# A change to a kernel

A Trainium2 kernel in raw Bass. Each change is traced through the code before it is run; then its result is given, and at the end why.

## The inputs

From the reference program:

~~~python
D_MODEL = 1024
BATCH = 1
SEQ = 256
DEPTH = 1
MIX_WIDTH = D_MODEL
SGU_GROUPS = 4
SGU_CH = D_MODEL // 8
SGU_WIDTH = SGU_GROUPS * SGU_CH
CHUNK = 128
DIFF_HEADS = 4
DIFF_QK_DIM = D_MODEL // 16
DIFF_V_DIM = 2 * DIFF_QK_DIM
DIFF_QK_WIDTH = DIFF_HEADS * 2 * DIFF_QK_DIM
DIFF_WIDTH = DIFF_HEADS * DIFF_V_DIM
Q_BLOCK = 128
IN_WIDTH = 2 * SGU_WIDTH + 2 * DIFF_QK_WIDTH + DIFF_WIDTH
MEM_LEN = 256
MEM_HEADS = 4
MEM_HEAD_DIM = D_MODEL // MEM_HEADS
MEM_WIDTH = MEM_HEADS * MEM_HEAD_DIM
N_GROUPS = 4
EXPERTS_PER_GROUP = 8
N_EXPERTS = N_GROUPS * EXPERTS_PER_GROUP
TOP_K = 2
D_EXPERT = D_MODEL // 2
EXPERT_BLOCK = 128
RMS_EPS = 1e-6
LN_EPS = 1e-5
N_MIXERS = 2
ATT_HEADS = 8
ATT_HEAD_DIM = D_MODEL // ATT_HEADS
MOBA_BLOCK = 256
MOBA_TOPK = 3
MOBA_QUERY_CHUNK = 32
MLSTM_HEADS = 8
MLSTM_DV = D_MODEL // MLSTM_HEADS
MLSTM_DQK = MLSTM_DV // 2
MLSTM_CHUNK = 64
GATE_SOFTCAP = 15.0
D_FF = 4 * D_MODEL
N_ATTN_LAYERS = (DEPTH + N_MIXERS - 1) // N_MIXERS
def setup_inputs(seed=0):
    out = dict(first_inputs(seed))
    for name, value in second_inputs(seed + 1).items():
        if name != "x":
            out[name + "_2"] = value
    return out
def setup_inputs(seed=0):
    import zlib
    import numpy as np
    out = dict(_drawn_inputs(seed))
    spreads = {}
    factors = {'sgu_ln_b': 3.914,
     'lambda_k1': 4.558,
     'lambda_q2': 4.616,
     'norm_xq': 2.844,
     'norm_mem': 3.618,
     'b_router_group': 50.016,
     'b_router_expert': 30.916,
     'norm_ffn': 3.055}
    for name, (base, spread) in spreads.items():
        noise = np.random.default_rng([zlib.crc32(name.encode()), seed]).standard_normal(out[name].shape)
        drawn = base * np.exp(spread * noise) if base else spread * noise
        out[name] = __import__('jax').numpy.asarray(drawn.astype(out[name].dtype))
    for name, factor in factors.items():
        out[name] = (out[name] * factor).astype(out[name].dtype)
    return out
~~~

## The kernel

This version passes the check below. Parts that the changes do not touch are left out, as marked.

~~~python
import math
import concourse.bass as bass
from concourse import mybir
F32 = mybir.dt.float32
I32 = mybir.dt.int32
F32R = mybir.dt.float32r
BF16 = mybir.dt.bfloat16
ALU = mybir.AluOpType
ACT = mybir.ActivationFunctionType
AX = mybir.AxisListType.X
P = 128
PIECE = 4096
UNIT = PIECE // 2
RING = 9
SLOTS = 64
TILE = 8192
# ... lines 17 to 28 left out
    def at(self, key):
        return self.sem, self.value[key]
# ... lines 31 to 78 left out
class Handoffs:
    AHEAD = 3
    def __init__(self, nc, prefix):
        names = ("onehot", "route", "piece", "xT_even", "xT_odd", "turned", "routeT", "gate_up_first", "gate_up", "silu", "hidden",
# ... lines 83 to 86 left out
    def at(self, name, experts):
        return self.sems[name], experts + self.AHEAD
# ... lines 89 to 94 left out
s2a s2b t0 q1
# ... lines 96 to 109 left out
pT00@4 pT01@5 pT10@6 pT11@7 +v0.0 +v0.1 -v0.0 -v0.1 q0 r1 k0 q1 s0 s1 k1 q2 t0 t1 s2 s3 k2 a0 a1
# ... lines 111 to 115 left out
def build_program(nc, a, out):
    _, S, D = a["x"].shape
    NH = S // P
# ... lines 119 to 126 left out
    NE = a["b_router_expert"].shape[1]
# ... lines 128 to 135 left out
    JT = P // SLOTS
    NR = NG + NE
    ROOT_D = float(D) ** -0.5
    assert ROOT_D == 2.0 ** -5
    PE, DVE, SC, POOL, SP = nc.tensor, nc.vector, nc.scalar, nc.gpsimd, nc.sync
    at = -(-nc.sbuf_base // 32) * 32
    ring = nc.alloc_sbuf_tensor("ring", [P, RING * PIECE], F32)
    arena = [nc.alloc_sbuf_tensor(f"arena{i}", [P, 2048], F32) for i in range(7)]
# ... lines 144 to 155 left out
    iota = nc.alloc_sbuf_tensor("iota", [P, P], F32)
# ... lines 157 to 178 left out
    lanes2, parts2 = pieces(3, 4, 5, 6), weight_parts("w2", slot_at(0), slot_at(0) + 2 * TILE)
    parts2.append([rounded(f"w2_{part}2", UNIT, slot_at(7) + k * TILE) for k, part in enumerate(("high", "low"))])
# ... lines 181 to 188 left out
    first = {
        "v.0": half_rows(w_z, 1, 0), "v.1": half_rows(w_z, 1, 1), "u0": columns(w_z, 0), "u1": columns(w_z, 1),
        "q0": columns(w_z, 4), "k0": columns(w_z, 6), "val.0": half_rows(w_z, 4, 0), "val.1": half_rows(w_z, 4, 1),
        "q1": columns(w_z, 5), "k1": columns(w_z, 7), "km0": columns(w_kv, 0), "km1": columns(w_kv, 1),
# ... lines 193 to 200 left out
    second = {
        "v0.0": half_rows(w_qkv, 4, 0), "v0.1": half_rows(w_qkv, 4, 1), "q0": columns(w_qkv, 0),
        "k0": columns(w_qkv, 4), "q1": columns(w_qkv, 1), "k1": columns(w_qkv, 5), "q2": columns(w_qkv, 2),
# ... lines 204 to 211 left out
    order1, order2 = list(first), list(second)
    w_first, w_second = a["w_gate_up_first"], a["w_gate_up_second"]
    def buffers(order, alone, three_from=None):
        of, before, held, turn, turns = {}, {}, {}, 0, (0, 1)
# ... lines 216 to 222 left out
    buffer1, buffer2 = buffers(order1, {"om3": "qm3"}, "km0"), buffers(order2, {"o3": None})
# ... lines 224 to 226 left out
    lane2_sem = [nc.alloc_semaphore(f"second_lane{i}") for i in range(len(lanes2))]
# ... lines 228 to 234 left out
    high2 = Count(nc, "second_high", order2)
    split2 = Count(nc, "second_split", order2)
    unit2 = Count(nc, "second_multiplied", order2)
    closed2 = Count(nc, "second_first_bank", [f"{t}.{h}.0" for t in "oy" for h in range(2)])
    early2 = Count(nc, "second_tokens0", [u for u in order2 if u[0] in "voy"])
    bank1 = Banks(nc, FIRST_BANKS, "first_")
    consts = Count(nc, "constants", ("zero", "ones", "half", "ident", "dist", "alibi", "iota", "tri1", "tri", "rank"))
# ... lines 242 to 272 left out
    gate_mm = Count(nc, "sgu_multiplied", (0, 1))
    sgu_high = Count(nc, "sgu_high", (0, 1))
# ... lines 275 to 323 left out
    MSCALE = float(MHD) ** -0.5
# ... lines 325 to 366 left out
        PE.matmul(o, lh, rh, start=start, stop=False, skip_group_check=True)
        PE.matmul(o, lh, rl, start=False, stop=False, skip_group_check=True)
        return PE.matmul(o, ll, rh, start=False, stop=stop, skip_group_check=True)
# ... lines 370 to 412 left out
    def round_high(u, order, lanes, lane_sem, parts, buffer, high, unit):
        n = order.index(u)
        SC.wait_ge(lane_sem[n % len(lanes)], 16 * (n // len(lanes) + 1))
        if buffer[1][u]:
            SC.wait_ge(*unit.at(buffer[1][u]))
        SC.activation(parts[buffer[0][u]][0][:, :], lanes[n % len(lanes)], ACT.Copy).then_inc(*high.inc(u))
# ... lines 419 to 433 left out
        SC.activation(dump, src, ACT.Square, scale=ROOT_D, accum_out=s).then_inc(*squares.inc(name))
# ... lines 435 to 437 left out
    def take_low(u, order, lanes, parts, buffer, high, split):
        n = order.index(u)
        DVE.wait_ge(*high.at(u))
        p = parts[buffer[0][u]]
        DVE.tensor_tensor(p[1][:, :], lanes[n % len(lanes)], p[0][:, :].bitcast(F32), ALU.subtract).then_inc(*split.inc(u))
    def turned_lows(plan, tag, h, dst, gain, count_tag=None, groups=(0, 1)):
        high, low = dst
# ... lines 445 to 453 left out
    def mean_and_scale(tag, h, dst, src):
        name, r = f"{tag}{h}", stat(tag, h)
        DVE.wait_ge(*squares.at(name))
        DVE.tensor_scalar(r, r, RMS_EPS, None, ALU.add).then_inc(*meansq.inc(name))
# ... lines 458 to 509 left out
    def first_gpsimd():
# ... lines 511 to 516 left out
        POOL.iota(alibi[:, :], pattern=[[1, S]], base=-P, channel_multiplier=-1,
# ... lines 518 to 521 left out
        POOL.iota(iota[:, :].rearrange("p (j s) -> p j s", j=JT), pattern=[[0, JT], [1, SLOTS]], base=1,
                  channel_multiplier=0, allow_small_or_imprecise_dtypes=True).then_inc(*consts.inc("iota"))
# ... lines 524 to 528 left out
        for n in range(NH):
# ... lines 530 to 534 left out
            POOL.tensor_tensor(v[:, n, :], v[:, n, :], bc[:, 512:1024], ALU.add).then_inc(*vgain.inc(n))
# ... lines 536 to 547 left out
        POOL.iota(rank, pattern=[[-1, NE]], base=NE, channel_multiplier=0,
# ... lines 549 to 551 left out
    def first_tensor():
# ... lines 553 to 596 left out
        def gating():
            PE.wait_ge(*vgain.at(1))
            PE.wait_ge(*masked.at("sguw"))
            for n in range(NH):
# ... lines 601 to 605 left out
                last.then_inc(*gate_mm.inc(n))
# ... lines 607 to 686 left out
        f("q1", hT)
# ... lines 688 to 783 left out
    def first_scalar():
        def high(u):
            round_high(u, order1, lanes1, lane1_sem, parts1, buffer1, high1, unit1)
# ... lines 787 to 797 left out
            SC.wait_ge(*unit1.at(u))
            evacuate(bank1, u, dst, scale, func)
        def diff_exp(u):
            h, qb = divmod(u, NH)
            nk = (qb + 1) * P
            sc = scratch(u).rearrange("p (i k) -> p i k", i=2)[:, :, 0:nk]
            st = stats(u)
            SC.wait_ge(*negmax.at(f"d{u}"))
            for i in range(2):
                last = SC.activation(sc[:, i, :], sc[:, i, :], ACT.Exp, bias=st[:, 2 + i:3 + i],
                                     accum_out=st[:, 4 + i:5 + i])
            last.then_inc(*exped.inc(f"d{u}"))
        def diff_turn_out(u):
            qb = u % NH
            SC.wait_ge(*probs_turned.at(f"d{u}"))
            SC.activation(scratch(u)[:, 256:256 + (qb + 1) * P], banks[bank1.bank[f"t{u}"]][:, 0:(qb + 1) * P],
                          ACT.Copy).then_inc(*bank1.inc(f"t{u}"))
        def o_copy(qb):
            SC.wait_ge(*applied.at(f"d{6 + qb}"))
            SC.activation(o_sb[qb].rearrange("p h n -> p (h n)"), banks[bank1.bank[f"O{qb}"]][:, :],
                          ACT.Copy).then_inc(*o_copied.inc(qb))
        def mem_exp(h):
            sc = scratch(h).rearrange("p (q k) -> p q k", q=NH)
            s_ps = banks[bank1.bank[f"ms{h}"]][:, :].rearrange("p (q k) -> p q k", q=NH)
            st = stats(h)
            SC.wait_ge(*negmax.at(f"m{h}"))
            for qb in range(NH):
                last = SC.activation(sc[:, qb, :], s_ps[:, qb, :], ACT.Exp, bias=st[:, 2 + qb:3 + qb], scale=MSCALE,
                                     accum_out=st[:, 4 + qb:5 + qb])
            last.then_inc(*bank1.inc(f"ms{h}"))
        def mem_turn_out(h):
            SC.wait_ge(*probs_turned.at(f"m{h}"))
            evacuate(bank1, f"mt{h}", scratch(h))
        def mem_out(h):
            SC.wait_ge(*applied.at(f"m{h}"))
            SC.activation(flat(omT[0][:, 2 * h:2 * h + 2, :]), banks[bank1.bank[f"mo{h}"]][:, :],
                          ACT.Copy).then_inc(*head_high.inc(f"m{h}"))
        SC.dma_start(gains[:, G_MIX, :], a["norm_mix"]).then_inc(*loads.inc("gain_mix"))
        SC.wait_ge(*consts.at("ones"))
        SC.activation(small[:, 120:121], ones[:, 0:1], ACT.Square).then_inc(*own_s.inc())
        SC.wait_ge(*loads.after("gain_mix", 1))
        turned_highs(bank1, "hT", 0, hT[0], G_MIX, groups=(0,))
        turned_highs(bank1, "hT", 1, hT[0], G_MIX, groups=(0,))
        rows_high("v.0")
        turned_highs(bank1, "hT", 0, hT[0], G_MIX, groups=(1,))
        turned_highs(bank1, "hT", 1, hT[0], G_MIX, groups=(1,))
        rows_high("v.1")
        high("u0")
        for h in range(NH):
            SC.wait_ge(*loads.after(f"x{h}", 1))
            square_sum(X[:, h, :], XN[:, h, :], f"h{h}", stat("h", h))
        for h in range(NH):
            SC.wait_ge(*loads.after(f"mem{h}", 1))
            square_sum(memX[:, h, :], arena[4][:, 1024 * h:1024 * (h + 1)], f"mem{h}", stat("mem", h))
        high("u1")
        for h in range(NH):
            scale_half("mem", h, memX, memX)
        for h, whole in ((0, early1), (1, unit1)):
            SC.wait_ge(*whole.at("v.1"))
            SC.wait_ge(*rstd.at(f"h{h}"))
            evacuate(bank1, f"v.{h}", v[:, h, :], stat("h", h), ACT.Gelu)
        high("q0")
        SC.wait_ge(*turned.at("rh"))
        evacuate_part(bank1, "rh", row_h)
        u_gelus("u0", flat(uT[:, 0:2, :]))
        high("k0")
        u_gelus("u1", flat(uT[:, 2:4, :]))
        SC.wait_ge(*loads.after("gain_mem", 1))
        turned_highs(bank1, "memT", 1, memT[0], G_MEM)
        turned_highs(bank1, "memT", 0, memT[0], G_MEM)
        high("val.0")
        SC.wait_ge(*lam_done.at("sums"))
        SC.activation(lam[:, 2:4], lam[:, 0:2], ACT.Exp).then_inc(*lam_exp.inc("exp"))
        SC.wait_ge(*turned.at("sguw"))
        evacuate(bank1, "sguw", flat(sgu_wT))
        high("val.1")
# ... lines 874 to 879 stand in the diff
        high("k1")
        diff_turn_out(0)
        diff_exp(2)
        SC.wait_ge(*vgain.at(1))
        high("km0")
        diff_turn_out(1)
        diff_exp(3)
        high("km1")
        SC.wait_ge(*mixed.at(1))
        for i in range(3):
            diff_turn_out(2 + i)
            diff_exp(4 + i)
            high(order1[12 + i])
            feature_out(f"km{i}", flat(kmT[:, 2 * i:2 * i + 2, :]))
        diff_turn_out(5)
        diff_exp(7)
        high("km3")
        diff_turn_out(6)
        high("out2")
        diff_turn_out(7)
        o_copy(0)
        o_copy(1)
        high("out3")
        SC.wait_ge(*lam_done.at("subln"))
        for qb in range(NH):
            if qb == 1:
                feature_out("km3", flat(kmT[:, 6:8, :]))
                high("vm0.0")
            SC.wait_ge(*turned.at(f"oT{qb}"))
            SC.activation(mixedT[0][:, 4:8, qb * P:(qb + 1) * P],
                          banks[bank1.bank[f"oT{qb}"]][:, :].rearrange("p (h t) -> p h t", t=P), ACT.Copy,
                          scale=small[:, 1:2]).then_inc(*o_high.inc(qb))
        high("vm0.1")
        high("vm1.0")
        for h in range(NH):
            SC.wait_ge(*bank1.freed(f"out.{h}.0"))
            SC.wait_ge(*bank1.freed(f"out.{h}.1"))
            square_sum(X[:, h, :], XN[:, h, :], f"xq{h}", stat("xq", h))
        for h in range(NH):
            scale_half("xq", h, XN, X)
        SC.wait_ge(*turned.at("oT1"))
        SC.wait_ge(*early1.at("vm0.1"))
        evacuate(bank1, "vm0.0", vm[:, 0, 0:512])
        high("qm0")
        SC.wait_ge(*unit1.at("vm0.1"))
        evacuate(bank1, "vm0.1", vm[:, 1, 0:512])
        SC.wait_ge(*loads.after("gains", 4))
        turned_highs(bank1, "xqT", 0, xqT[0], G_XQ)
        turned_highs(bank1, "xqT", 1, xqT[0], G_XQ)
        high("qm1")
        feature_out("qm0", flat(qmT[:, 0:2, :]))
        high("qm2")
        high("qm3")
        feature_out("qm1", flat(qmT[:, 2:4, :]))
        SC.wait_ge(*turned.at("xqT11"))
        mem_exp(0)
        high("vm1.1")
        mem_turn_out(0)
        feature_out("qm2", flat(qmT[:, 4:6, :]))
        mem_exp(1)
        high("om0")
        mem_turn_out(1)
        mem_out(0)
        feature_out("qm3", flat(qmT[:, 6:8, :]))
        mem_exp(2)
        high("om1")
        SC.wait_ge(*early1.at("vm1.1"))
        evacuate(bank1, "vm1.0", vm[:, 0, 512:1024])
        SC.wait_ge(*unit1.at("vm1.1"))
        evacuate(bank1, "vm1.1", vm[:, 1, 512:1024])
        mem_out(1)
        mem_exp(3)
        high("om2")
        mem_turn_out(2)
        mem_turn_out(3)
        high("om3")
# ... lines 956 to 990 left out
    def first_vector():
        def low(u):
            take_low(u, order1, lanes1, parts1, buffer1, high1, split1)
# ... lines 994 to 1006 left out
        def diff_soft_a(u):
# ... lines 1008 to 1016 left out
            for i, name in enumerate((f"s{u}a", f"s{u}b")):
                DVE.scalar_tensor_tensor(out=sc[:, i, :], in0=alibi[:, S - nk:S], scalar=slopes[h],
                                         in1=banks[bank1.bank[name]][:, 0:nk], op0=ALU.mult,
                                         op1=ALU.add).then_inc(*bank1.inc(name))
# ... lines 1021 to 1025 left out
        def diff_soft_b(u):
# ... lines 1027 to 1034 left out
            DVE.scalar_tensor_tensor(out=sc[:, 0, :], in0=sc[:, 0, :], scalar=st[:, 6:7], in1=sc[:, 1, :],
                                     op0=ALU.mult, op1=ALU.add).then_inc(*softened.inc(f"d{u}"))
        def o_norm_a(qb):
# ... lines 1038 to 1043 left out
            DVE.tensor_reduce(ost, osq, AX, ALU.add).then_inc(*bank1.inc(f"O{qb}"))
            DVE.wait_ge(*bank1.freed(f"O{qb}"))
            DVE.tensor_scalar(ost, ost, 1.0 / P, RMS_EPS, ALU.mult, ALU.add).then_inc(*meansq.inc(f"o{qb}"))
# ... lines 1047 to 1070 left out
        def add_to_x(tag, h):
            DVE.wait_ge(*(early1 if h == 0 else unit1).at(f"{tag}3"))
            for j in range(2):
                xs = X[:, h, 512 * j:512 * (j + 1)]
                name = f"{tag}.{h}.{j}"
                DVE.tensor_tensor(xs, banks[bank1.bank[name]][:, :], xs, ALU.add).then_inc(*bank1.inc(name))
        def token_chunks(h):
            DVE.wait_ge(*turned.at(f"fT{h}0"))
            DVE.tensor_tensor(XT[:, 0:4, h * P:(h + 1) * P],
                              banks[bank1.bank[f"fT{h}0"]][:, :].rearrange("p (c t) -> p c t", c=4),
                              gains[:, G_FFN, 0:4].unsqueeze(2).to_broadcast([P, 4, P]),
                              ALU.mult).then_inc(*bank1.inc(f"fT{h}0"))
        def token_mean(h):
            DVE.wait_ge(*squares.at(f"ffn{h}"))
            DVE.tensor_scalar(stat("ffn", h), stat("ffn", h), RMS_EPS, None, ALU.add).then_inc(*meansq.inc(f"ffn{h}"))
        def token_rows_low(h):
            high, low = rows_high_low
            DVE.wait_ge(*rows_s.at(f"ffn{h}"))
            DVE.scalar_tensor_tensor(out=low[:, h, :], in0=X[:, h, :], scalar=stat("ffn", h), in1=high[:, h, :].bitcast(F32),
                                     op0=ALU.mult, op1=ALU.subtract).then_inc(*rows_low.inc(h))
        def logits_copy(h):
            DVE.wait_ge(*logits_mm.at(f"turned{h}"))
            DVE.tensor_scalar(logT[:, h, :], banks[bank1.bank[f"logT{h}"]][0:NR, 0:P], 1.0, None,
                              ALU.mult).then_inc(*bank1.inc(f"logT{h}"))
        turned_lows(bank1, "hT", 0, hT, G_MIX, groups=(0,))
        rows_lows("v.0")
        turned_lows(bank1, "hT", 1, hT, G_MIX, groups=(0,))
        for h in range(NH):
            turned_lows(bank1, "hT", h, hT, G_MIX, groups=(1,))
        rows_lows("v.1")
        low("u0")
        for h in range(NH):
            r = stat("h", h)
            DVE.wait_ge(*squares.at(f"h{h}"))
            DVE.tensor_scalar(r, r, RMS_EPS, None, ALU.add).then_inc(*meansq.inc(f"h{h}"))
        for h in range(NH):
            DVE.wait_ge(*rstd.at(f"h{h}"))
            DVE.tensor_scalar(wide_h[:, h * P:(h + 1) * P], ones[:, :], stat("h", h), None,
                              ALU.mult).then_inc(*norm_wide.inc(f"h{h}"))
        for h in range(NH):
            DVE.wait_ge(*loads.after(f"mem{h}", 1))
            mean_and_scale("mem", h, memX, memX)
        low("u1")
        features_out("u0", uT[:, 0:2, :], 1.0)
        DVE.wait_ge(*bank1.freed("v.0"))
        DVE.wait_ge(*bank1.freed("v.1"))
        for g in range(G8):
            DVE.bn_stats(moments[:, g, :], vg[:, g, :]).then_inc(*own_v.inc())
        DVE.wait_ge(*own_v.last())
        for g in range(G8):
            DVE.bn_aggr(mean_var[:, g, :], moments[:, g, :]).then_inc(*own_v.inc())
        DVE.wait_ge(*own_v.last())
        DVE.tensor_scalar(var, mean_var[:, :, 1], LN_EPS, None, ALU.add).then_inc(*meansq.inc("sgu"))
        low("q0")
        features_out("u1", uT[:, 2:4, :], 1.0)
        low("k0")
        turned_lows(bank1, "memT", 1, memT, G_MEM)
        DVE.wait_ge(*rstd.at("sgu"))
        for n in range(NH):
            for g in range(n * GROUPS, (n + 1) * GROUPS):
                last = DVE.tensor_scalar(vg[:, g, :], vg[:, g, :], mean_var[:, g, 0:1], var[:, g:g + 1], ALU.subtract,
                                         ALU.mult)
            last.then_inc(*vnorm.inc(n))
        low("val.0")
        DVE.wait_ge(*loads.after("lambda", 5))
        DVE.tensor_tensor(lam_tmp, lam_rows[:, 0::2, :], lam_rows[:, 1::2, :], ALU.mult).then_inc(*own_v.inc())
        DVE.wait_ge(*own_v.last())
        DVE.tensor_reduce(lam[:, 0:2], lam_tmp, AX, ALU.add).then_inc(*lam_done.inc("sums"))
        features_out("q0", qT[:, 0:2, :], float(DQK) ** -0.5)
        features_out("k0", kT[:, 0:2, :], 1.0)
        DVE.wait_ge(*lam_exp.at("exp"))
        DVE.tensor_tensor(lam[:, 0:1], lam[:, 3:4], lam[:, 2:3], ALU.subtract).then_inc(*lam_done.inc("minus"))
        turned_lows(bank1, "memT", 0, memT, G_MEM)
        DVE.wait_ge(*lam_done.at("minus"))
        DVE.tensor_scalar(lam[:, 0:1], lam[:, 0:1], -LAMBDA_INIT, None, ALU.add).then_inc(*lam_done.inc("neg"))
        DVE.tensor_scalar(small[:, 1:2], subln, 1.0 - LAMBDA_INIT, None, ALU.mult).then_inc(*lam_done.inc("subln"))
        low("val.1")
        diff_soft_a(0)
        DVE.wait_ge(*lam_done.at("subln"))
# ... lines 1150 to 1162 stand in the diff
                              ALU.subtract).then_inc(*mixed.inc(n))
        for h in range(NH):
            DVE.wait_ge(*(early1 if h == 0 else unit1).at("val.1"))
            DVE.tensor_scalar(vv[:, h, :], banks[bank1.bank[f"val.{h}"]][:, :], stat("h", h), None,
                              ALU.mult).then_inc(*bank1.inc(f"val.{h}"))
        low("k1")
        diff_soft_a(2)
        diff_soft_b(2)
        diff_soft_a(3)
        low("km0")
        diff_soft_b(3)
        features_out("q1", qT[:, 2:4, :], float(DQK) ** -0.5)
        features_out("k1", kT[:, 2:4, :], 1.0)
        low("km1")
        for i in range(3):
            diff_soft_a(4 + i)
            diff_soft_b(4 + i)
            low(order1[12 + i])
        diff_soft_a(7)
        diff_soft_b(7)
        low("km3")
        low("out2")
        o_norm_a(0)
        o_norm_b(0)
        o_norm_a(1)
        for qb in range(NH):
            if qb == 1:
                o_norm_b(1)
                low("out3")
            DVE.wait_ge(*o_high.at(qb))
            o = slice(qb * P, (qb + 1) * P)
            DVE.scalar_tensor_tensor(
                out=mixedT[1][:, 4:8, o], in0=banks[bank1.bank[f"oT{qb}"]][:, :].rearrange("p (h t) -> p h t", t=P),
                scalar=small[:, 1:2], in1=mixedT[0][:, 4:8, o].bitcast(F32), op0=ALU.mult,
                op1=ALU.subtract).then_inc(*bank1.inc(f"oT{qb}"))
        low("vm0.0")
        low("vm0.1")
        add_to_x("out", 0)
        add_to_x("out", 1)
        low("vm1.0")
        for h in range(NH):
            mean_and_scale("xq", h, XN, X)
        low("qm0")
        turned_lows(bank1, "xqT", 0, xqT, G_XQ)
        turned_lows(bank1, "xqT", 1, xqT, G_XQ)
        low("qm1")
        low("qm2")
        mem_soft_a(0)
        low("qm3")
        mem_soft_b(0)
        mem_soft_a(1)
        low("vm1.1")
        mem_soft_b(1)
        mem_soft_a(2)
        low("om0")
        mem_low(0)
        mem_soft_b(2)
        mem_soft_a(3)
        low("om1")
        mem_low(1)
        mem_soft_b(3)
        low("om2")
        low("om3")
        mem_low(2)
        mem_low(3)
        add_to_x("om", 0)
        token_chunks(0)
        token_mean(0)
        add_to_x("om", 1)
        token_mean(1)
        logits_copy(0)
        token_chunks(1)
        token_rows_low(0)
        token_rows_low(1)
        logits_copy(1)
        choose_experts()
# ... lines 1239 to 1243 left out
    def choose_experts():
# ... lines 1245 to 1264 left out
        for h in range(NH):
            DVE.wait_ge(*rstd.at(f"ffn{h}"))
            last = DVE.scalar_tensor_tensor(out=logits[:, h, :], in0=banks[bank1.bank["logits"]][:, 64 * h:64 * h + NR],
                                            scalar=stat("ffn", h), in1=rb, op0=ALU.mult, op1=ALU.add)
# ... lines 1269 to 1277 left out
        DVE.tensor_reduce(gate_g, eg, AX, ALU.add).then_inc(*own_v.inc())
# ... lines 1279 to 1285 left out
        for h in range(NH):
            DVE.tensor_reduce(el[:, h, :], tmp[:, h, :].rearrange("p (g e) -> p e g", g=NG), AX, ALU.add).then_inc(*own_v.inc())
# ... lines 1288 to 1293 left out
        DVE.scalar_tensor_tensor(out=el2, in0=hot1, scalar=-3.0e38, in1=el, op0=ALU.mult, op1=ALU.add).then_inc(*own_v.inc())
# ... lines 1295 to 1301 left out
        DVE.tensor_scalar(den, e2, 1.0, None, ALU.add).then_inc(*own_v.inc())
        first_max_d(hot2, EPG)
        DVE.reciprocal(den, den).then_inc(*chosen.inc("den"))
        DVE.tensor_tensor(asel, hot1, hot2, ALU.add).then_inc(*own_v.inc())
# ... lines 1306 to 1308 left out
    def find_places():
# ... lines 1310 to 1312 left out
        DVE.scalar_tensor_tensor(out=place, in0=ranks[:, 0:2 * NE].rearrange("p (h n) -> p h n", h=NH), scalar=1.0,
                                 in1=assigned, op0=ALU.add, op1=ALU.mult).then_inc(*own_v.inc())
        DVE.wait_ge(*own_v.last())
    def weigh_choice():
# ... lines 1317 to 1326 left out
        DVE.tensor_tensor(wsel, wsel, el2, ALU.add).then_inc(*own_v.inc())
# ... lines 1328 to 1331 left out
    def find_spill():
# ... lines 1333 to 1335 left out
        DVE.tensor_scalar(spill_flag[:, :], m1[0:1, 0, :], float(SLOTS), None, ALU.is_gt).then_inc(*spill_known.inc("flag"))
# ... lines 1337 to 1345 left out
    XTE = [arena[i][:, 0:KC * TRIO * SLOTS].rearrange("p (c s) -> p c s", c=KC) for i in (2, 0)]
# ... lines 1347 to 1349 left out
    SP_IOTA = arena[5][:, 1792:1792 + P]
# ... lines 1351 to 1353 left out
    HOT = NH * TRIO * SLOTS
    ONEHOT = [rounded(f"onehot{i}", HOT, arena_at + 5 * TILE + 4 * (512 + i * HOT))[:, :]
              .rearrange("p (h s) -> p h s", h=NH) for i in range(2)]
    TURNS = 3 * SLOTS
    ROUTE = arena[3][:, 512:512 + 3 * NH * TURNS].rearrange("p (b h s) -> p b h s", b=3, h=NH)
# ... lines 1359 to 1363 left out
    def gather(q, trio, p, buffer, bank, width=TRIO * SLOTS):
        if p == 0:
            PE.wait_ge(*q.at("onehot", trio + 1))
# ... lines 1367 to 1374 left out
    def gather_even(q, trio, p, buffer, width=TRIO * SLOTS):
        PE.wait_ge(*q.at("xT_odd", 2 * trio + p // 2))
        gather(q, trio, p, buffer, GATH, width)
    def gather_odd(q, trio, p, buffer, width=TRIO * SLOTS):
        PE.wait_ge(*q.at("xT_even", 2 * trio + p // 2 + 1))
        gather(q, trio, p, buffer, GATH, width)
    def turn_route(q, turn_, b, o, built, bank):
        PE.wait_ge(*q.at("route", built))
        PE.wait_ge(*q.at("routeT", turn_))
        for h in range(NH):
            last = PE.transpose(bank[:, h * P:(h + 1) * P], ROUTE[:, b, h, o * SLOTS:o * SLOTS + P], ident[:, :])
        last.then_inc(*q.inc("turned"))
    def gate_up(q, n, place, buffer, e, half, chunks_=range(KC // 2)):
        xs = XTE[buffer][:, :, e * SLOTS:(e + 1) * SLOTS]
        wgu = piece(place).rearrange("p (c m n) -> p m c n", c=KC // 2, m=2)
        for c in chunks_:
            k = half * KC // 2 + c
            for t in range(JT):
                last = PE.matmul(GU[t * SLOTS:(t + 1) * SLOTS, 0:NGU], xs[:, k, :],
                                 wgu[:, :, c, t * (DE // JT):(t + 1) * (DE // JT)], start=k == 0, stop=k == KC - 1,
                                 tile_position=(0, t * SLOTS), skip_group_check=True)
# ... lines 1396 to 1404 left out
    def down(q, n, weights, odd):
# ... lines 1406 to 1408 left out
        for k in range(K4):
            o = (k % HCH) * P + (k // HCH) * SLOTS
            for t in range(JT):
                last = PE.matmul(DN[t * SLOTS:(t + 1) * SLOTS, 0:NY], HT[:, o:o + SLOTS],
                                 wd[:, k, (t ^ odd) * NY:((t ^ odd) + 1) * NY], start=k == 0, stop=k == K4 - 1,
                                 tile_position=(0, t * SLOTS), skip_group_check=True)
# ... lines 1415 to 1428 left out
    def xT_even_out(q, trio, p, buffer, gate_up_read, width=TRIO * SLOTS):
# ... lines 1430 to 1444 left out
    def y_high_out(q, n, b, odd, turned_, scattered, halves_done=None):
# ... lines 1446 to 1448 left out
        for i in range(JT):
            p, t = slice(i * SLOTS, (i + 1) * SLOTS), i ^ odd
# ... lines 1451 to 1454 left out
    def build_onehots(q, e, width, buffer, places, pieces_read):
        DVE.wait_ge(*q.at("piece", pieces_read))
        wide = [P, NH, width, SLOTS]
        DVE.tensor_tensor(ONEHOT[buffer][:, :, 0:width * SLOTS].rearrange("p h (j s) -> p h j s", j=width),
                          pos[:, :, bass.ds(e, width)].unsqueeze(3).to_broadcast(wide),
                          places[:, 0:SLOTS].unsqueeze(1).unsqueeze(1).to_broadcast(wide),
                          ALU.is_equal).then_inc(*q.inc("onehot"))
    def build_route(q, e, b, turned_):
        DVE.wait_ge(*q.at("turned", turned_))
        first = iota[:, :].rearrange("p (j s) -> p j s", j=JT)
        for h in range(NH):
            blocks = ROUTE[:, b, h, :].rearrange("p (j s) -> p j s", j=3)
            DVE.tensor_scalar(blocks[:, 0::2, :], first, pos[:, h, bass.ds(e, 1)], wts[:, h, bass.ds(e, 1)],
                              ALU.is_equal, ALU.mult)
            last = DVE.tensor_scalar(blocks[:, 1, :], iota[:, 0:SLOTS], pos[:, h, bass.ds(e + 1, 1)],
                                     wts[:, h, bass.ds(e + 1, 1)], ALU.is_equal, ALU.mult)
        last.then_inc(*q.inc("route"))
    def build_lone_route(q, e, turned_):
        DVE.wait_ge(*q.at("turned", turned_))
        first = SP_IOTA.rearrange("p (j s) -> p j s", j=JT)
        for h in range(NH):
            blocks = ROUTE[:, 0, h, :].rearrange("p (j s) -> p j s", j=3)
            last = DVE.tensor_scalar(blocks[:, 0::2, :], first, pos[:, h, bass.ds(e, 1)], wts[:, h, bass.ds(e, 1)],
                                     ALU.is_equal, ALU.mult)
        last.then_inc(*q.inc("route"))
    def xT_odd_out(q, trio, p, buffer, bank, gate_up_read, width=TRIO * SLOTS):
# ... lines 1481 to 1487 left out
    def routeT_out(q, turn_, b, o, scattered, bank):
        DVE.wait_ge(*q.at("turned", turn_ + 1))
        DVE.wait_ge(*q.at("scattered", scattered))
        DVE.tensor_reduce(SLOT_WEIGHT[:, b, o:o + 1], bank[:, 0:NH * P], AX, ALU.add).then_inc(*q.inc("slot_weight"))
# ... lines 1492 to 1497 left out
    def y_low_out(q, n, b, odd, halves_done=None, first_low=None):
        for i in range(JT):
# ... lines 1500 to 1503 left out
            p, t = slice(i * SLOTS, (i + 1) * SLOTS), i ^ odd
# ... lines 1505 to 1574 left out
    def vector_step(n, n0, trio, pair):
# ... lines 1576 to 1578 left out
        if s == 2:
            build_onehots(q, n + 4, TRIO, buffer, iota, NPIECES * trio + NPIECES)
# ... lines 1581 to 1603 left out
            SP.dma_start(piece(first)[:, hi], w_first[n][:, hi]).then_inc(place_sem[first], 16)
            SP.wait_ge(quarters, 2)
            SP.dma_start(piece(second)[:, lo], w_second[n][:, lo]).then_inc(place_sem[second], 16)
            SP.wait_ge(*q.at("gate_up", 1))
            SP.dma_start(piece(second)[:, hi], w_second[n][:, hi]).then_inc(place_sem[second], 16)
        else:
            SP.wait_ge(*q.at("down", n - 3))
            load_piece(first, w_first[n], place_sem[first])
            SP.wait_ge(*q.at("gate_up_first", n - 2))
            load_piece(second, w_second[n], place_sem[second])
            SP.wait_ge(*q.at("gate_up", n - 2))
            load_piece(dn, w_down[n], place_sem[dn])
    def tensor_begin():
        for h in range(NH):
            PE.wait_ge(*rows_s.at(f"ffn{h}"))
            PE.wait_ge(*rows_low.at(h))
        first, second, dn = places_of(0)
        gather(q, 0, 0, 0, GATH)
        gather(q, 0, 1, 0, DN)
        PE.wait_ge(place_sem[first], 16)
        PE.wait_ge(*bank1.freed("ranks"))
        PE.wait_ge(*q.at("xT_even", 1))
        gate_up(q, 0, first, 0, 0, 0, (0, 1)).then_inc(quarters, 1)
        gather(q, 0, 2, 0, GATH)
        PE.wait_ge(*q.at("xT_odd", 1))
        gate_up(q, 0, first, 0, 0, 0, (2, 3))
        gather(q, 0, 3, 0, DN)
        PE.wait_ge(*q.at("xT_even", 2))
        PE.wait_ge(place_sem[second], 16)
        gate_up(q, 0, second, 0, 0, 1, (0, 1)).then_inc(quarters, 1)
        turn_route(q, 0, 0, 0, 1, MISC)
        PE.wait_ge(*q.at("xT_odd", 2))
        gate_up(q, 0, second, 0, 0, 1, (2, 3))
        PE.wait_ge(*q.at("routeT", 1))
        turn_hidden(q, 0)
        turn_route(q, 1, 0, 1, 1, GU)
        PE.wait_ge(place_sem[dn], 16)
        down(q, 0, piece(dn), 0)
    def scalar_begin():
        for p in (0, 2):
            xT_even_out(q, 0, p, 0, 0)
        silu_out(q, 0)
        hiddenT_out(q, 0)
        y_high_out(q, 0, 0, 0, 2, 0)
    def vector_begin():
        DVE.wait_ge(*consts.at("iota"))
        build_onehots(q, 0, TRIO, 0, iota, 0)
        find_spill()
        weigh_choice()
        xT_odd_out(q, 0, 1, 0, DN, 0)
        build_route(q, 0, 0, 0)
        xT_odd_out(q, 0, 3, 0, DN, 0)
        build_onehots(q, TRIO, TRIO, 1, iota, 0)
        routeT_out(q, 0, 0, 0, 0, MISC)
        hidden_out(q, 0)
        routeT_out(q, 1, 0, 1, 0, GU)
    tensor_begin()
    scalar_begin()
    vector_begin()
    ROUNDS = (NE - 2) // (2 * TRIO)
    assert NE == 2 + 2 * TRIO * ROUNDS
    def round_of_experts(i, first):
        for j in range(2 * TRIO):
            if first:
                early_loads(2 + j) if j < 5 else expert_loads(q, 7, 7)
            else:
                expert_loads(q, i * (2 * TRIO) + (2 + j), 2 * TRIO + 2 + j)
            n1, trio1, pair1 = i * (2 * TRIO) + (1 + j), i * 2 + (1 + j) // TRIO, i * TRIO + (1 + j) // 2
            tensor_step(n1, 1 + j, None if first else i, trio1, pair1)
            scalar_step(n1, 1 + j, trio1, pair1)
            vector_step(n1, 1 + j, trio1, pair1)
    round_of_experts(0, True)
    with nc.Fori(1, ROUNDS) as i:
        round_of_experts(i, False)
    LAST = NE // 2 - 1
    last_rows_high, last_rows_low = nc.alloc_semaphore("last_rows_high"), nc.alloc_semaphore("last_rows_low")
# ... lines 1680 to 1692 stand in the diff
            SP.wait_ge(*split2.at(order2[n - len(lanes2)]))
        c = second[u].shape[1]
        SP.dma_start(lanes2[n % len(lanes2)].rearrange("p (c n) -> p c n", c=c),
                     second[u]).then_inc(lane2_sem[n % len(lanes2)], 16)
    SP.wait_ge(*q.at("gate_up", NE - 2))
    SP.wait_ge(*q.at("down", NE - 2))
    for u in order2[0:4]:
        load_second(u)
    SP.wait_ge(*q.at("gate_up", NE - 1))
    for u in order2[4:6]:
        load_second(u)
    load_row("norm_final", a["norm_final"].rearrange("(l n) -> l n", l=1))
    for u in order2[6:8]:
        load_second(u)
    engines = (PE, DVE, SC, POOL, SP)
    for engine in engines:
        engine.wait_ge(*spill_known.at("flag"))
    spill = nc.values_load(spill_flag[0:1, 0:1], min_val=0, max_val=1)
    sq = Handoffs(nc, "spill_")
    spill_sem = [nc.alloc_semaphore(f"spill_weights{i}") for i in range(3)]
    spill_iota_sem = nc.alloc_semaphore("spill_iota")
    SPILL_GATE, SPILL_DOWN = 7, 2
    passes = S // SLOTS - 1
    def spill_sync(e, n):
        SP.wait_ge(*sq.at("down", n))
        for place, src, sem in ((SPILL_GATE, w_first, spill_sem[0]), (SPILL_GATE + 1, w_second, spill_sem[1]),
                                (SPILL_DOWN, w_down, spill_sem[2])):
            load_piece(place, expert_of(src, e), sem)
    def spill_tensor(n):
        gather_even(sq, n, 0, 0, SLOTS)
        gather_odd(sq, n, 1, 0, SLOTS)
        gather_even(sq, n, 2, 0, SLOTS)
        gather_odd(sq, n, 3, 0, SLOTS)
        PE.wait_ge(*sq.at("hiddenT", n))
        turn_route(sq, 2 * n, 0, 0, n + 1, MISC)
        for part in (0, 1):
            PE.wait_ge(spill_sem[part], (n + 1) * 16)
        PE.wait_ge(*sq.at("xT_even", 2 * n + 2))
        PE.wait_ge(*sq.at("xT_odd", 2 * n + 2))
        PE.wait_ge(*sq.at("hidden", n))
        gate_up(sq, n, SPILL_GATE, 0, 0, 0)
        gate_up(sq, n, SPILL_GATE + 1, 0, 0, 1)
        turn_route(sq, 2 * n + 1, 0, 1, n + 1, MISC)
        PE.wait_ge(*sq.at("routeT", 2 * n + 2))
        turn_hidden(sq, n)
        PE.wait_ge(spill_sem[2], (n + 1) * 16)
        down(sq, n, piece(SPILL_DOWN), 0)
        scatter(sq, n + 1, 2 * n + 2, 0, 0, False)
        scatter(sq, n + 1, 2 * n + 2, 0, 1, True)
    def spill_scalar(n):
        for p in (0, 2):
            xT_even_out(sq, n, p, 0, n, SLOTS)
        silu_out(sq, n)
        hiddenT_out(sq, n)
        y_high_out(sq, n, 0, 0, 2 * n + 2, n)
    def spill_vector(e, n):
        build_onehots(sq, e, 1, 0, SP_IOTA, NPIECES * n)
        build_lone_route(sq, e, 2 * n)
        for p in (1, 3):
            xT_odd_out(sq, n, p, 0, GATH, n, SLOTS)
        routeT_out(sq, 2 * n, 0, 0, n, MISC)
        routeT_out(sq, 2 * n + 1, 0, 1, n, MISC)
        hidden_out(sq, n)
        y_low_out(sq, n, 0, 0)
    last_pair_scattered = nc.alloc_semaphore("last_pair_scattered")
    rows_cleared = nc.alloc_semaphore("rows_cleared")
    with nc.If(spill > 0):
        scatter(q, NE, NE, LAST % 3, 0, False)
# ... lines 1761 to 1779 stand in the diff
        for t in range(JT):
            for y in Y[t]:
                DVE.memset(y[:, :].bitcast(F32), 0.0).then_inc(rows_cleared, 1)
        PE.wait_ge(rows_cleared, 2 * JT)
    tokens0_scattered = nc.alloc_semaphore("tokens0_scattered")
    scatter(q, NE, NE, LAST % 3, 0, False, tokens0_scattered, (last_rows_low, 1))
    scatter(q, NE, NE, LAST % 3, 1, True)
    bank2 = Banks(nc, SECOND_BANKS, "second_")
    xT2 = [chunks(rounded("xT_high", 2048, arena_at + 2 * TILE)), chunks(rounded("xT_low", 2048, slot_at(2)))]
    o_parts = [chunks(rounded("o_high", 2048, arena_at + 6 * TILE)), chunks(rounded("o_low", 2048, slot_at(2) + TILE))]
    hidden_parts = [rounded("hidden_high", 8192, arena_at + 3 * TILE), rounded("hidden_low", 8192, slot_at(7))]
    wide, row = [{r: arena_piece(f"norm_{name}_{r}", at_ + 1024 * i) for r, at_ in (("r1", slot_at(8)), ("r2", slot_at(2) + TILE))}
                 for i, name in enumerate(("wide", "row"))]
    hid = [t[:, :].rearrange("p (f t) -> p f t", t=S) for t in hidden_parts]
    q2T, k2T, v2 = chunks(arena[3]), chunks(arena[4]), tok(arena[5])
    part_sq = Count(nc, "part_squares", [f"{t}{h}{j}" for t in ("a", "y") for h in range(NH) for j in range(2)])
    sq_high = Count(nc, "squared_high", range(NF))
    sq_low = Count(nc, "squared_low", range(NF))
    added = Count(nc, "added", [f"{t}{h}{j}" for t in ("a", "y") for h in range(NH) for j in range(2)])
    stored = nc.alloc_semaphore("stored")
    def second_sync():
        load_second(order2[8])
        SP.wait_ge(*z_gained.at(1))
        load_row("mix_post", a["norm_mix_post_2"])
        for u in order2[9:25]:
            load_second(u)
        SP.wait_ge(*added.at("a11"))
        load_row("ffn_post", a["norm_ffn_post_2"])
        for u in order2[25:]:
            load_second(u)
        for h in range(NH):
            for j in range(2):
                o = slice(512 * j, 512 * (j + 1))
                SP.wait_ge(*added.at(f"y{h}{j}"))
                SP.dma_start(out[0, h * P:(h + 1) * P, o], X[:, h, o]).then_inc(stored, 16)
        SP.wait_ge(stored, 16 * NH * 2)
    def second_gpsimd():
        for h in range(NH):
            rsqrt(f"p{h}", small[:, 20 + h:21 + h])
            r1 = small[:, 16 + 2 * h:17 + 2 * h]
            POOL.tensor_tensor(r1, r1, minus_half[:, 0:1], ALU.pow).then_inc(*rstd.inc(f"z{h}"))
        rsqrt("a0", small[:, 16:17])
        rsqrt("a1", small[:, 18:19])
        rsqrt("pre0", stat("pre", 0))
        rsqrt("pre1", stat("pre", 1))
        rsqrt("y0", small[:, 16:17])
        rsqrt("y1", small[:, 18:19])
    def second_tensor():
        def f(u, x, ready=()):
            features(u, bank2, split2, unit2, parts2, buffer2, x, ready)
        def r(u, x, into, first_row, n_rows, closing, ready=None, halves=(0, 1), closed=None):
            rows(u, bank2, split2, unit2, early2, parts2, buffer2, x, into, first_row, n_rows, closing, ready, halves,
                 closed=closed)
        def out_rows(tag, x, unit, of, halves=(0, 1)):
            into = [[f"{tag}.{h}.{j}" for j in range(2)] for h in range(NH)]
            if unit == 0:
                for h in halves:
                    for j in range(2):
                        open_bank(bank2, f"{tag}.{h}.{j}")
            r(f"{tag}{unit}", x, into, 2 * unit, 2, unit == of - 1, halves=halves, closed=closed2)
        def own_scores(h):
            if h % 2 == 0:
                PE.wait_ge(*bank2.freed(f"q{h // 2}"))
                PE.wait_ge(*bank2.freed(f"k{h // 2}"))
            bank = open_bank(bank2, f"s{h}")
            for qb in range(NH):
                nk = (qb + 1) * P
                last = PE.matmul(bank[:, qb * S:qb * S + nk], q2T[:, h, qb * P:(qb + 1) * P], k2T[:, h, 0:nk],
                                 start=True, stop=True)
            last.then_inc(*scored.inc(f"a{h}"))
        def own_turn(h):
            sc = scratch(h)
            PE.wait_ge(*softened.at(f"a{h}"))
            bank = open_bank(bank2, f"t{h}")
            PE.transpose(bank[:, 0:P], sc[:, 0:P], ident[:, :])
            PE.transpose(bank[:, P:2 * P], sc[:, S:S + P], ident[:, :])
# ... lines 1856 to 1885 left out
        open_pair("v0")
        for half in range(2):
            r(f"v0.{half}", xT2, [["v0.0"], ["v0.1"]], 4 * half, 4, half == 1,
# ... lines 1889 to 1892 left out
        f("q1", xT2)
# ... lines 1894 to 1946 left out
    def second_scalar():
        def high(u):
            round_high(u, order2, lanes2, lane2_sem, parts2, buffer2, high2, unit2)
# ... lines 1950 to 2008 left out
        high("q1")
# ... lines 2010 to 2045 left out
        for h, whole in ((0, early2), (1, unit2)):
# ... lines 2047 to 2066 left out
        for h, whole in ((0, early2), (1, unit2)):
# ... lines 2068 to 2071 left out
    def second_vector():
        def low(u):
            take_low(u, order2, lanes2, parts2, buffer2, high2, split2)
        def gained(tag, into, h, names):
            s = small[:, 16 + 2 * h:18 + 2 * h]
            for j in range(2):
                o = slice(512 * j, 512 * (j + 1))
                DVE.wait_ge(*part_sq.at(f"{tag}{h}{j}"))
                if j == 1:
                    DVE.tensor_scalar(s[:, 0:1], s[:, 0:1], s[:, 1:2], RMS_EPS, ALU.add,
                                      ALU.add).then_inc(*meansq.inc(f"{tag}{h}"))
                DVE.tensor_tensor(into[:, h, o], banks[bank2.bank[names[j]]][:, :], bc[:, o],
                                  ALU.mult).then_inc(*bank2.inc(names[j]))
        QSCALE = float(DH2) ** -0.5
# ... lines 2086 to 2093 left out
        def features_out(u, dst, scale):
            DVE.wait_ge(*unit2.at(u))
# ... lines 2096 to 2099 left out
        def z_mean(h):
            s1, s2 = small[:, 16 + 2 * h:18 + 2 * h], small[:, 20 + h:21 + h]
            DVE.wait_ge(*squares.at(f"zr{h}"))
            DVE.tensor_scalar(s1[:, 0:1], s1[:, 0:1], RMS_EPS, None, ALU.add).then_inc(*own_v.inc())
            DVE.wait_ge(*own_v.last())
            DVE.wait_ge(*squares.at(f"z{h}"))
            DVE.scalar_tensor_tensor(out=s2, in0=s1[:, 0:1], scalar=RMS_EPS, in1=s2, op0=ALU.mult,
                                     op1=ALU.add).then_inc(*meansq.inc(f"p{h}"))
        def own_soft_a(h):
# ... lines 2109 to 2114 left out
            for qb in range(NH):
                nk = (qb + 1) * P
                last = DVE.scalar_tensor_tensor(out=sc[:, qb, 0:nk], in0=alibi[:, S - nk:S], scalar=slopes2[h],
                                                in1=s_ps[:, qb, 0:nk], op0=ALU.mult, op1=ALU.add)
# ... lines 2119 to 2139 left out
        def add_post(tag, h, of):
            DVE.wait_ge(*rstd.at(f"{tag}{h}"))
            for j in range(2):
                o = slice(512 * j, 512 * (j + 1))
                DVE.wait_ge(*bank2.freed(f"{of}.{h}.{j}"))
                DVE.scalar_tensor_tensor(out=X[:, h, o], in0=XN[:, h, o], scalar=small[:, 16 + 2 * h:17 + 2 * h],
                                         in1=X[:, h, o], op0=ALU.mult, op1=ALU.add).then_inc(*added.inc(f"{tag}{h}{j}"))
        def value_out(j, h):
            DVE.wait_ge(*(early2 if h == 0 else unit2).at(f"v{j}.1"))
# ... lines 2149 to 2151 left out
        def norm_kept(i):
            if i >= 2:
                DVE.wait_ge(*sq_high.at(i - 2))
            DVE.wait_ge(*unit2.at(f"f{i}"))
# ... lines 2156 to 2172 left out
        for c4 in range(2):
            for h in range(NH):
                turned_lows(bank2, "pT", h, xT2, G_PRE2, groups=(c4,))
            if c4 == 0:
                low("v0.1")
# ... lines 2178 to 2189 left out
        low("q1")
# ... lines 2191 to 2194 left out
        features_out("q1", q2T[:, 2:4, :], QSCALE)
# ... lines 2196 to 2246 left out
        for h in range(NH):
            r = stat("pre", h)
            DVE.wait_ge(*squares.at(f"pre{h}"))
            DVE.tensor_scalar(r, r, RMS_EPS, None, ALU.add).then_inc(*meansq.inc(f"pre{h}"))
# ... lines 2251 to 2302 left out
~~~

## The check

Each version is built for the chip and then run in the instruction-level simulator with its race detector on. The run must end, and the outputs must be finite and agree with the reference within bounds. A version can fail by a data race, a semaphore race, a deadlock, NaN or inf, wrong values, a read of memory that it has not written, or a refusal by the build. The simulator fills memory that was never written with NaN and refuses most reads of bytes that still belong to an earlier tile.

## Change 1, to the kernel above

~~~diff
--- before.py
+++ after.py
@@ -874,6 +874,7 @@
         diff_exp(0)
         diff_exp(1)
         high("q1")
+        SC.wait_ge(*gate_mm.at(1))
         for n in range(NH):
             SC.wait_ge(*bank1.freed(f"g{n}"))
             SC.activation(mixedT[0][:, 0:4, n * P:(n + 1) * P], gated[n], ACT.Copy).then_inc(*sgu_high.inc(n))
@@ -1150,13 +1151,15 @@
         diff_soft_b(0)
         diff_soft_a(1)
         diff_soft_b(1)
-        low("q1")
-        DVE.wait_ge(*gate_mm.at(1))
         DVE.wait_ge(*bank1.freed("sguw"))
         DVE.wait_ge(*u_gelu.at("u1"))
         for n in range(NH):
+            DVE.wait_ge(*gate_mm.at(n))
             DVE.tensor_tensor(gated[n], banks[bank1.bank[f"g{n}"]][:, :].rearrange("p (g t) -> p g t", g=GROUPS),
                               uT[:, :, n * P:(n + 1) * P], ALU.mult).then_inc(*bank1.inc(f"g{n}"))
+            if n == 0:
+                low("q1")
+        for n in range(NH):
             DVE.wait_ge(*sgu_high.at(n))
             o = slice(n * P, (n + 1) * P)
             DVE.tensor_tensor(mixedT[1][:, 0:4, o], gated[n], mixedT[0][:, 0:4, o].bitcast(F32),
@@ -1680,13 +1683,13 @@
     tensor_step(NE - 1, NE - 1, None, (NE - 1) // TRIO, LAST, more=False)
     silu_out(q, NE - 1)
     hiddenT_out(q, NE - 1)
+    round_high("v0.0", order2, lanes2, lane2_sem, parts2, buffer2, high2, unit2)
     y_high_out(q, NE - 1, LAST % 3, 1, NE, LAST, last_rows_high)
-    round_high("v0.0", order2, lanes2, lane2_sem, parts2, buffer2, high2, unit2)
     round_high("v0.1", order2, lanes2, lane2_sem, parts2, buffer2, high2, unit2)
     y_low_out(q, NE - 2, LAST % 3, 0)
     hidden_out(q, NE - 1)
+    take_low("v0.0", order2, lanes2, parts2, buffer2, high2, split2)
     y_low_out(q, NE - 1, LAST % 3, 1, last_rows_high, last_rows_low)
-    take_low("v0.0", order2, lanes2, parts2, buffer2, high2, split2)
     def load_second(u):
         n = order2.index(u)
         if n >= len(lanes2):
@@ -1761,19 +1764,19 @@
         scatter(q, NE, NE, LAST % 3, 1, False, last_pair_scattered)
         for engine in engines:
             engine.wait_ge(last_pair_scattered, 1)
-        for m in range(passes):
-            if m:
-                DVE.wait_ge(*sq.at("onehot", m * NE))
-                DVE.wait_ge(*sq.at("route", m * NE))
-            if m == 0:
-                DVE.memset(ROUTE[:, 0, :, SLOTS:2 * SLOTS], 0.0).then_inc(spill_iota_sem, 1)
-            DVE.tensor_scalar(SP_IOTA, iota[:, :], float(SLOTS * (m + 1)), None, ALU.add).then_inc(spill_iota_sem, 1)
+        DVE.memset(ROUTE[:, 0, :, SLOTS:2 * SLOTS], 0.0).then_inc(spill_iota_sem, 1)
+        DVE.tensor_scalar(SP_IOTA, iota[:, :], 0.0, None, ALU.add).then_inc(spill_iota_sem, 1)
+        with nc.Fori(0, passes) as m:
+            DVE.wait_ge(*sq.at("onehot", m * NE))
+            DVE.wait_ge(*sq.at("route", m * NE))
             DVE.wait_ge(spill_iota_sem, m + 2)
+            DVE.tensor_scalar(SP_IOTA, SP_IOTA, float(SLOTS), None, ALU.add).then_inc(spill_iota_sem, 1)
             with nc.Fori(0, NE) as e:
                 n = e + m * NE
                 spill_sync(e, n)
                 spill_tensor(n)
                 spill_scalar(n)
+                DVE.wait_ge(spill_iota_sem, m + 3)
                 spill_vector(e, n)
         for engine in engines:
             engine.wait_ge(*sq.at("scattered", passes * NE))
~~~

### Trace

1. The hunks.
- Hunk 1 (first_scalar): adds `SC.wait_ge(*gate_mm.at(1))` after `high("q1")`.
- Hunk 2 (first_vector): the single `gate_mm.at(1)` wait becomes `gate_mm.at(n)` per trip. `low("q1")` moves to after the n = 0 multiply. The loop splits into a multiply loop and a subtract loop. It touches banks g0 and g1, `gated`, `uT`, `mixedT`, `sgu_high` and `split1`.
- Hunk 3 (tail of the experts): `round_high("v0.0")` moves before `y_high_out(NE - 1)` on ScalarE. `take_low("v0.0")` moves before `y_low_out(NE - 1)` on VectorE. It touches `lanes2[0]`, `parts2`, `lane2_sem[0]`, `high2`, `split2`, `last_rows_high` and `last_rows_low`.
- Hunk 4 (spill branch): the Python loop over `m` becomes `nc.Fori(0, passes)`. `SP_IOTA` is now updated in place, and the `spill_iota_sem` waits are renumbered.

2. Hunk 2, bank reads. PE does `last.then_inc(*gate_mm.inc(n))` for n = 0 and 1. Trip 0 waits for value 1 and reads g0, and trip 1 waits for value 2 and reads g1. Could VectorE read g0 while PE writes g1 in the same bank? The Trainium skill, PSUM — Partial Sum Buffer, states that two engines collide on the same bank and quadrant. The read is `banks[bank1.bank[f"g{n}"]][:, :]`, a whole bank per name. Before the change both groups were complete before either was read, so g0 and g1 are live together and must be different banks. No collision follows.

3. Could ScalarE read g0 together with VectorE? Its copy reads `gated[n]`, after `bank1.freed(f"g{n}")`, and does not read the bank. That wait is the increment on the multiply that writes `gated[n]`, so the read is ordered.

4. Why hunk 1? The copy writes `mixedT[0][:, 0:4, ...]`. Before the change, VectorE's wait for `gate_mm.at(1)` covered it transitively. Now `freed("g0")` implies only `gate_mm` 0, and the added wait restores the order for whatever the second gating group reads. VectorE's write of `gated[0]` now follows only `gate_mm` 0. If `gated[0]` shared bytes with `v[:, 1, :]` or `sgu_wT`, PE's second group would still be reading them. The allocation of `gated` is left out, and the printed lines show no overlap.

5. Moving `low("q1")` later. Does PE need `split1("q1")` before `gating()`? If so, VectorE waiting on `gate_mm` 0 would close a cycle. The call order in first_tensor is left out. Gating itself waits on `vgain.at(1)` and `masked.at("sguw")`. On ScalarE, `high("q1")` precedes the new wait, and `take_low` waits on `high.at("q1")`, so that edge is forward. `u_gelu("u1")` and `freed("sguw")` come earlier in ScalarE's stream. On `split1`, the order val.1, q1, k1 is unchanged.

6. The subtract loop. `DVE.wait_ge(*sgu_high.at(n))` follows ScalarE's copy, which followed `freed(g{n})`. The same-engine read of `gated[n]` is therefore ordered through ScalarE. Both multiplies now precede both subtracts. If `gated[0]` and `gated[1]` were one buffer, trip 1 would overwrite it early, but they are indexed per n. ScalarE's copy 0 needs `gate_mm` 1 and `freed(g0)`, and neither depends on the subtracts.

7. Hunk 3, ScalarE. For "v0.0", n = 0, so it waits for `lane2_sem[0] >= 16`. SP issues that load after `q.at("gate_up", NE - 2)` and `q.at("down", NE - 2)`, and neither needs `y_high_out(NE - 1)`. No cycle arises.

8. Hunk 3, the write. The copy writes `parts2[buffer][0]`, placed by `weight_parts("w2", slot_at(0), slot_at(0) + 2 * TILE)`, which aliases the ring of expert weights. Before the change it came after `y_high_out(q, NE - 1, ...)`, which reads the result of the last `down` and so follows all of the last expert's PE weight reads. Now it is covered only by `hiddenT_out(NE - 1)`, meaning gate_up of the last expert is done, and by SP's waits through `down` at NE - 2.

9. Which ring place does the last `down` read? RING = 9 with three pieces per expert gives a period of three experts. The lanes are `pieces(3, 4, 5, 6)`, loaded after `down` and `gate_up` counts at NE - 2.
- The early loads of experts 4 to 6 wait for `q.at("down", n - 3)`, with `at` adding AHEAD = 3. For these the first place reuses the place freed by an earlier `down`, so the places rotate.
- The spill code uses `SPILL_GATE, SPILL_DOWN = 7, 2`. These avoid the lanes 3–6 and also pieces 0 and 1, which are held by v0.0 and v0.1 parts written before the branch.
- A piece is 4096 × 4 = 16384 bytes, or 2·TILE. So piece 0 holds the high and low of v0.0, piece 1 holds those of v0.1, and piece 2 is free.
- That layout would fit a last expert sitting at 7, 8 and 2, with pieces 0 and 1 holding earlier weights.
- `places_of` is left out, so this is not established. The printed lines do not show the last `down` reading piece 0 or 1.

10. Hunk 3, VectorE. `take_low("v0.0")` waits on `high2("v0.0")` and writes `p[1]`, the low part. It now follows `hidden_out(NE - 1)` and no longer follows `y_low_out(NE - 1)`, so it is not ordered after the last `down`. The question of step 9 applies here too. ScalarE's `hiddenT_out(NE - 1)` needs `hidden_out(NE - 1)`, which still precedes `take_low`, so no cycle forms. `y_high_out` and `y_low_out` only start later.

11. Hunk 4, counts, with passes = 256/64 − 1 = 3. Before the loop the semaphore reaches 2.
- m = 0 waits for 2, adds 64, increments to 3, and the inner wait is 3.
- m = 1 waits for 3 and the inner wait is 4.
- m = 2 waits for 4 and the inner wait is 5.
`SP_IOTA` equals iota + 64, + 128, + 192, the same as `SLOTS * (m + 1)`. The wait for 2 has two possible increments, both on VectorE, and it needs both.

12. Hunk 4, hazards. The in-place update must follow the previous pass's reads by `build_onehots` and `build_lone_route`. The waits `sq.at("onehot", m * NE)` and `sq.at("route", m * NE)` give that, with value 3 at m = 0, which matches the AHEAD offset. The Trainium skill, VectorE: DVE Perf Modes, warns that same-engine read-after-write needs a semaphore. `m + 2` guards the in-place read and `m + 3` guards the readers. Input and output coincide exactly, so there is no partial overlap.

13. Hunk 4, build. `m` is now a register, so `n = e + m * NE` is an expression of two registers. It feeds waits such as `(n + 1) * 16` and `2 * n + 2` on four engines. `n` was already a register expression through `e`, and the nested loop adds register demand whose limit the Trainium skill does not say. No Python test or `float()` of `m` remains. The largest wait values are unchanged.

14. Weighing. No printed line shows a certain fault, and the counts and values of the spill loop agree. The riskiest new accesses are the earlier writes of the v0.0 parts into the ring. They are closed by `hiddenT_out(NE - 1)`, which follows gate_up of the last expert, provided the last expert's down weights lie outside piece 0. Next in risk are a cycle through `low("q1")` and register pressure in the nested loop. The forecast is a pass.

Verdict before the run: it passes the check (chance of passing: 62 in 100).

### Result

The version passed the check. It also gave the right result on a Trainium2 chip.

## Why change 1 passed

A near version failed with a data race:

~~~text
RaceCondition: Single-core race (core 0)
WRITE(mixed_high_67) without proper synchronization with prior op READ(arena6) which is PE instruction #312, but this WRITE is only synchronized with PE instructions through #311.
Prior Instruction I-573 :  PE Matmult wait:S[first_bank4_free]>=3 out=[dt.float32@bank4_set:[[512, 128], [1, 512]]] in=[dt.float32@arena6_set+512:[[2048, 1], [1, 512]], dt.float32@ones_set:[[128, 1], [1, 128]]] start_tensor_calc=True stop_tensor_calc=False tile_size=(32, 128) tile_position=(0, 0) 
[cut]
~~~

From that version to this one:

~~~diff
--- before.py
+++ after.py
@@ -875,4 +875,5 @@
         diff_exp(1)
         high("q1")
+        SC.wait_ge(*gate_mm.at(1))
         for n in range(NH):
             SC.wait_ge(*bank1.freed(f"g{n}"))
@@ -1771,5 +1772,4 @@
             DVE.wait_ge(spill_iota_sem, m + 2)
             DVE.tensor_scalar(SP_IOTA, SP_IOTA, float(SLOTS), None, ALU.add).then_inc(spill_iota_sem, 1)
-            DVE.wait_ge(spill_iota_sem, m + 3)
             with nc.Fori(0, NE) as e:
                 n = e + m * NE
@@ -1777,4 +1777,5 @@
                 spill_tensor(n)
                 spill_scalar(n)
+                DVE.wait_ge(spill_iota_sem, m + 3)
                 spill_vector(e, n)
         for engine in engines:
~~~

The weakest place is ScalarE's copy into `mixedT[0][:, 0:4, n * P:(n + 1) * P]`. The rule comes from the message: this write must follow, through some chain of waits, every PE read of the same bytes.

In the earlier kernel the chain ran through VectorE. `DVE.wait_ge(*gate_mm.at(1))` preceded both multiplies, so `bank1.freed("g0")` implied that both gating groups were done. With `gate_mm.at(n)` per trip, `freed("g0")` implies only group 0.

The near version lacked `SC.wait_ge(*gate_mm.at(1))`. Its write of `mixed_high_67` was synchronized with PE through #311 and raced #312 (I-573). That matmul has `start_tensor_calc=True`, writes bank4, and reads 512 elements of one partition at `arena6_set+512` together with `ones`. So `mixed_high` shares bytes with `arena6`; the allocation is not printed. #311 is likely the last matmul of group 0, #312 likely the opening matmul of group 1, and the write likely the n = 0 copy.

The added wait puts ScalarE behind `last.then_inc(*gate_mm.inc(n))` for n = 1. The Trainium skill, TensorE: Matmul & The Clock Gate, says that matmuls complete in program order, so that increment covers #312 if it lies in group 1. The only other difference between the two versions moves VectorE's `spill_iota_sem` wait for `m + 3` inside the spill branch, long after this copy, so the added ScalarE wait is the line that removes the race. The near version on a chip: not run.

The trace in hindsight. Step 4 decided it: `freed("g0")` now implies only group 0, and the added wait restores the order. Step 14 ranked the ring writes as riskiest; the race shown lay at step 4's copy.

Step 13 is false in "The largest wait values are unchanged": the largest wait on `spill_iota_sem` rises from 4 to 5. Step 9 overstates what is written before the branch: the low part of v0.1 is taken after it, by `low("v0.1")` in `second_vector`.

Steps 2, 4, 5 and 6 rested on left-out lines, and steps 8 to 10 on a guessed ring layout. The pass settles that the nested loop builds, that `low("q1")` closes no cycle, and that the detector saw no race on the v0.0 parts or `gated`. No output shows whether the spill branch executed, so steps 11 and 12 rest on their counts.

To carry over. When a wait for a whole set of matmul groups is narrowed to one group per trip, list the other engines that were ordered only through that wait. Check that each of their writes still follows PE's last read of any bytes it may alias.
